# A change to a kernel

A Trainium2 kernel in raw Bass. Each change is traced through the code before it is run; then its result is given, and at the end why.

## The inputs

From the reference program:

~~~python
D_MODEL = 2048
BATCH = 1
SEQ = 256
DEPTH = 2
HEAD_DIM = 128
EPS = 1e-6
NEG = -1e30
NUM_BUCKETS = 32
MAX_DISTANCE = 2048
NSA_HEADS = 8
NSA_GROUPS = 2
NSA_HPG = NSA_HEADS // NSA_GROUPS
NSA_BLOCK = 64
NSA_TOPK = 16
NSA_WINDOW = 512
NSA_QCHUNK = 32
DIL_PAIRS = ((128, 1), (512, 4), (2048, 16))
DIL_GROUPS = 3
DIL_HPG = 4
DIL_HEADS = DIL_GROUPS * DIL_HPG
DIL_QCHUNK = 32
MLA_HEADS = 16
MLA_Q_RANK = 1536
MLA_KV_RANK = 512
MLA_NOPE = 128
MLA_ROPE = 64
MLA_V = 128
MLA_QBLOCK = 128
ROPE_THETA = 10000.0
A_Q = NSA_HEADS * HEAD_DIM
A_KV = 6 * NSA_GROUPS * HEAD_DIM
A_G3 = 3 * NSA_HEADS
A_GATE = NSA_HEADS * HEAD_DIM
B_QKV = 3 * DIL_HEADS * HEAD_DIM
B_GATE = DIL_HPG * HEAD_DIM
EVEN_IN = A_Q + A_KV + A_G3 + A_GATE + B_QKV + B_GATE
EVEN_MIX = A_GATE + B_GATE
ODD_MIX = MLA_HEADS * MLA_V
ODD_IN = MLA_Q_RANK + MLA_KV_RANK + MLA_ROPE + ODD_MIX
kernel_name = "hybrid_nsa_dilated_mla_trunk"
_drawn_inputs = setup_inputs
def setup_inputs(seed: int = 0) -> dict:
    key = jax.random.key(seed)
    ks = jax.random.split(key, 16)
    ne = (DEPTH + 1) // 2
    no = DEPTH // 2
    def nrm(k, shape, scale):
        return jax.random.normal(k, shape, jnp.float32) * scale
    return {
        "x": nrm(ks[0], (BATCH, SEQ, D_MODEL), 1.0),
        "rel_bias": nrm(ks[1], (NUM_BUCKETS, NSA_HEADS + DIL_HEADS), 0.2),
        "norm_w": 1.0 + nrm(ks[2], (DEPTH, D_MODEL), 0.02),
        "final_norm_w": 1.0 + nrm(ks[3], (D_MODEL,), 0.02),
        "ev_w_in": nrm(ks[4], (ne, D_MODEL, EVEN_IN), D_MODEL ** -0.5),
        "nsa_cmp_pos": nrm(ks[5], (ne, 2, NSA_BLOCK, HEAD_DIM), 0.1),
        "nsa_cmp_w1": nrm(ks[6], (ne, 2, NSA_BLOCK * HEAD_DIM, HEAD_DIM), (NSA_BLOCK * HEAD_DIM) ** -0.5),
        "nsa_cmp_w2": nrm(ks[7], (ne, 2, HEAD_DIM, HEAD_DIM), HEAD_DIM ** -0.5),
        "ev_w_out": nrm(ks[8], (ne, EVEN_MIX, D_MODEL), 0.5 * EVEN_MIX ** -0.5),
        "od_w_in": nrm(ks[9], (no, D_MODEL, ODD_IN), D_MODEL ** -0.5),
        "mla_q_norm": 1.0 + nrm(ks[10], (no, MLA_Q_RANK), 0.02),
        "mla_w_qb": nrm(ks[11], (no, MLA_Q_RANK, MLA_HEADS * (MLA_NOPE + MLA_ROPE)), MLA_Q_RANK ** -0.5),
        "mla_kv_norm": 1.0 + nrm(ks[12], (no, MLA_KV_RANK), 0.02),
        "mla_w_kvb": nrm(ks[13], (no, MLA_KV_RANK, MLA_HEADS * (MLA_NOPE + MLA_V)), MLA_KV_RANK ** -0.5),
        "od_w_out": nrm(ks[14], (no, ODD_MIX, D_MODEL), 0.5 * ODD_MIX ** -0.5),
    }
def setup_inputs(seed=0):
    import zlib
    import numpy as np
    out = dict(_drawn_inputs(seed))
    spreads = {}
    factors = {'rel_bias': 5.492,
     'norm_w': 8.0,
     'final_norm_w': 2.941,
     'nsa_cmp_pos': 7.598,
     'mla_q_norm': 8.0,
     'mla_kv_norm': 8.0}
    for name, (base, spread) in spreads.items():
        noise = np.random.default_rng([zlib.crc32(name.encode()), seed]).standard_normal(out[name].shape)
        drawn = base * np.exp(spread * noise) if base else spread * noise
        out[name] = __import__('jax').numpy.asarray(drawn.astype(out[name].dtype))
    for name, factor in factors.items():
        out[name] = (out[name] * factor).astype(out[name].dtype)
    return out
~~~

## The kernel

This version passes the check below. Parts that the changes do not touch are left out, as marked.

~~~python
import math
from contextlib import ExitStack
import numpy as np
import concourse.bass as bass
from concourse import mybir
P = 128
D_MODEL, SEQ, HD = 2048, 256, 128
EPS, NEG = 1e-6, -1e30
NT = SEQ // P
KD = D_MODEL // P
BUCKETS, MAX_DIST = 32, 2048
NSA_HEADS, NSA_GROUPS, NSA_BLOCK = 8, 2, 64
NSA_HPG = NSA_HEADS // NSA_GROUPS
NCMP = SEQ // NSA_BLOCK
DIL = ((128, 1), (512, 4), (2048, 16))
DG, DH = 3, 4
HEADS_B = NSA_HEADS + DG * DH
MH, QR, KVR, NOPE, ROPE, MV = 16, 1536, 512, 128, 64, 128
KQ, KKV = QR // P, KVR // P
EVEN_MIX = NSA_HEADS + DH
PB = 8
PW = PB * P
R = 4
XR = 4
LEAD = R - 1
TW = 3 * P
RRW = 3 * P
N_V, N_DIL = 0, NT * 2 * PB
N_KSW = N_DIL + DH * 16
KSW_ORDER = "k" + "kww" * 7 + "ww"
N_NSA = N_KSW + len(KSW_ORDER)
N_WOE = N_NSA + NSA_HEADS * 4
# ... lines 33 to 39 left out
T_KSW = T_DIL + DH * 8
T_NSA = T_KSW + 4
T_WOE = T_NSA + NSA_HEADS * 2
T_LAT = T_WOE + KD
T_PE = T_LAT + KQ + KKV + 1
T_VM = T_PE + MH // 2
T_MLA = T_VM + 8
T_WOO = T_MLA + MH * 3
MID_WOE, MID_PE = 0, 9
# ... lines 49 to 55 stand in the diff
G_NSA = DH * DG
G_MLA = G_NSA + NSA_HEADS * 3
U_BIAS, U_CBIAS, U_NORM0, U_GATE3, U_GATE3T, U_CMP, U_CMPS, U_CMP2, U_NORM1, U_NORMQ, U_NORMKV, U_NORMF = \
    range(12)
DVE_TURN = {"dil": 4, "nsa": 6, "lat": 4, "mla": 6, "woo": 8}
def ms_count(use):
    return use + 1 - (use > U_CMP)
class Tally:
    def __init__(self, eng, sem):
        self.eng, self.sem, self.base, self.n = eng, sem, 0, 0
    def link(self, ins):
        ins.then_inc(self.sem, 1)
        self.n += 1
        self.eng.wait_ge(self.sem, self.base + self.n)
# ... lines 70 to 75 left out
def trunk(nc, x_in, w_stream, w_gate3, w_cmp2, cmp_pos, table, norms, q_norm, kv_norm,
          onehot, onehot_cmp, row_mask, cmp_mask, cmp_valid, causal, rope_cs, ident_in, sel_in, y_out):
# ... lines 78 to 84 left out
    bias_rows = nc.dram_tensor("bias_rows", (HEADS_B, P, RRW), f32)
    ctx = ExitStack()
    with ctx:
        def sb(name, shape, dt=f32, into=ctx):
            return into.enter_context(nc.sbuf_tensor(name, shape, dt))
        def sem(name):
            return ctx.enter_context(nc.semaphore(name))
        hH, hL = sb("hH", [P, KD, SEQ], f32r), sb("hL", [P, KD, SEQ], f32r)
# ... lines 93 to 106 left out
        ident, ones = sb("ident", [P, P]), sb("ones", [P, P])
        nrm = sb("nrm", [P, 3, KD])
        qn, kvn = sb("qn", [P, KQ]), sb("kvn", [P, KKV])
# ... lines 110 to 115 left out
        sel = sb("sel", [16, 8])
# ... lines 117 to 120 left out
        oneh = sb("oneh", [BUCKETS, RRW], into=start)
        oneh_c = sb("oneh_c", [BUCKETS, NT * NCMP, P], into=start)
# ... lines 123 to 134 left out
        w2 = sb("w2", [P, 2, P], into=even)
        posT = sb("posT", [P, 2, NSA_BLOCK], into=even)
# ... lines 137 to 140 left out
        cbias = sb("cbias", [P, NSA_HEADS, NT * NCMP], into=even)
        cmask = sb("cmask", [P, NT * NCMP], into=even)
        cvalid = sb("cvalid", [P, NT, NCMP], into=even)
        pcmp, pcmp_s = sb("pcmp", [P, NT, NCMP], into=even), sb("pcmp_s", [P, NT, NCMP], into=even)
        pcmpT = sb("pcmpT", [NCMP, SEQ], into=even)
        tab = sb("tab", [BUCKETS, HEADS_B], into=even)
        rmask, rows = sb("rmask", [HEADS_B, RRW], into=even), sb("rows", [HEADS_B, RRW], into=even)
        g3w = sb("g3w", [P, KD, 24], into=even)
# ... lines 149 to 151 left out
        g3s = sb("g3s", [P, NSA_HEADS, NT, 3], into=even)
# ... lines 153 to 156 left out
        probs_o = sb("probs_o", [P, 1, TW], into=odd)
        probsT_o = sb("probsT_o", [P, 1, TW], into=odd)
# ... lines 159 to 162 left out
        cossin, cmask_m = sb("cossin", [P, 2, SEQ], into=odd), sb("cmask_m", [P, TW], into=odd)
        odd.close()
        yw = sb("yw", [P, KD, SEQ])
        PROBS = {"dil": (probs_e, probsT_e), "nsa": (probs_e, probsT_e), "mla": (probs_o, probsT_o)}
        def bank(name, banks=1):
            return ctx.enter_context(nc.psum_tensor(name, [P, banks, 512], f32))
        proj, S, PT, O, MS = bank("proj", 2), bank("S", 3), bank("PT"), bank("O"), bank("MS")
        loaded = [sem(f"piece_loaded{s}") for s in range(R)]
        x_loaded = [sem(f"x_loaded{c}") for c in range(KD // 2)]
        consts_a, consts_b, consts_odd = sem("consts_early"), sem("consts_late"), sem("consts_odd")
        rows_ready = sem("rows_ready")
        rows_stored, bias_loaded = sem("rows_stored"), sem("bias_loaded")
        stored, x_stored = sem("stored"), sem("x_stored")
        xr_loaded = [sem(f"xr_loaded{c}") for c in range(XR)]
        hi_split, lo_split, piece_used = sem("hi_split"), sem("lo_split"), sem("piece_used")
        mid_tile, tile_taken = sem("mid_tile"), sem("tile_taken")
        h_hi, h_lo, g3_hi, g3_lo = sem("h_hi"), sem("h_lo"), sem("g3_hi"), sem("g3_lo")
        x_new, lat_z, lat_hi, lat_lo = sem("x_new"), sem("lat_z"), sem("lat_hi"), sem("lat_lo")
        ms_ready, ms_taken = sem("ms_ready"), sem("ms_taken")
        inv_ready, rfac_ready = sem("inv_ready"), sem("rfac_ready")
        squares, squares_used, acc_ready = sem("squares"), sem("squares_used"), sem("acc_ready")
        scores_ready, logits_ready = sem("scores_ready"), sem("logits_ready")
        exp_ready, probs_ready = sem("exp_ready"), sem("probs_ready")
        pt_ready, pt_taken = sem("pt_ready"), sem("pt_taken")
        out_ready, out_taken = sem("out_ready"), sem("out_taken")
        mix_hi, mix_lo = sem("mix_hi"), sem("mix_lo")
        gz_ready, gt_ready = sem("gz_ready"), sem("gt_ready")
        v_copied, qp_copied = sem("v_copied"), sem("qp_copied")
        kc_hi, kc_lo, csum_ready = sem("kc_hi"), sem("kc_lo"), sem("csum_ready")
        kcp_ready, cz_ready, ct_ready, cs_ready = sem("kcp_ready"), sem("cz_ready"), sem("ct_ready"), sem("cs_ready")
        g3z_ready, g3t_ready, g3c_ready = sem("g3z_ready"), sem("g3t_ready"), sem("g3c_ready")
        rope_z, rope_s = sem("rope_z"), sem("rope_s")
        pool_set, pool_chain, dve_chain = sem("pool_set"), sem("pool_chain"), sem("dve_chain")
        y_ready = sem("y_ready")
        block = ctx.enter_context(nc.Block())
        @block.sync
        def _(sp):
            sp.dma_start(nrm[:], norms).then_inc(consts_a, 16)
            for c in range(KD // 2):
# ... lines 202 to 211 stand in the diff
            last = N_END // R
            with sp.Fori(2, last) as i:
                for s in range(R):
                    sp.wait_ge(lo_split, i * R + (s - R + 1))
                    sp.dma_start(raw[:, s, :],
                                 w_stream[ds(i * R + s, 1)].rearrange("a p n -> p (a n)")).then_inc(loaded[s], 16)
            for s in range(N_END % R):
                sp.wait_ge(lo_split, last * R + s - R + 1)
                sp.dma_start(raw[:, s, :], w_stream[last * R + s]).then_inc(loaded[s], 16)
            for c in range(4):
                sp.wait_ge(y_ready, c + 1)
                sp.dma_start(y_out[:, 4 * c:4 * c + 4, :], yw[:, 4 * c:4 * c + 4, :]).then_inc(stored, 16)
            sp.wait_ge(stored, 64)
        @block.gpsimd
        def _(pool):
# ... lines 227 to 236 left out
            for k in range(BIAS_SETS):
# ... lines 238 to 240 left out
                heads = slice(NSA_HEADS + k, HEADS_B, DH) if k < DH else slice(2 * (k - DH), 2 * (k - DH) + 2)
                src = rows[heads].rearrange("h (a n) -> h a n", a=1)
                pool.dma_start(bias_rows.ap()[heads], src.to_broadcast([src.shape[0], P, RRW])).then_inc(rows_stored, 16)
            def copy_v_dilated(d):
                pool.wait_ge(tile_taken, T_DIL)
                for g in range(DG):
                    src = vt[:, :, ds(d * P + 512 * (g + 1), P)]
# ... lines 248 to 275 left out
            for lo, hi in ((0, KQ), (KQ, KQ + KKV)):
                for c in range(lo, hi):
                    pool.wait_ge(lat_z, c + 1)
                    if c == lo:
                        pool.wait_ge(ms_taken, U_NORM1 + 1 if lo == 0 else U_NORMQ + 1)
# ... lines 281 to 288 left out
            with pool.Fori(0, MH // 2) as i:
                pool.wait_ge(scores_ready, i * 2 + A_MLA)
                pool.wait_ge(tile_taken, T_MLA)
                copy_qpe(i)
                for b in range(2):
                    pool.wait_ge(out_ready, i * 2 + b + A_MLA)
# ... lines 295 to 307 left out
        def _(act):
            def split(n, s, count):
                act.wait_ge(loaded[s], count * 16)
                if not isinstance(n, int) or n >= R:
                    act.wait_ge(piece_used, n - (R - 1))
                act.activation(wH[:, s], raw[:, s], ACT.Copy).then_inc(hi_split, 1)
# ... lines 314 to 322 left out
            def exps(a, kind):
                act.wait_ge(logits_ready, a + 1)
                probs = PROBS[kind][0]
                if kind == "dil":
                    for t in range(NT):
                        v = probs[:, :, 0:P] if t == 0 else probs[:, :, P:TW]
                        e = act.activation(v, v, ACT.Exp, bias=nmx[:, t, 0:1], scale=SC_EVEN,
                                           accum_out=den[:, t, 0:1])
                if kind == "nsa":
                    act.activation(pcmp[:], pcmp[:], ACT.Exp, scale=SC_EVEN)
                if kind in ("nsa", "mla"):
                    for g in range(2 if kind == "nsa" else 1):
                        for t in range(NT):
                            v = probs[:, g, 0:P] if t == 0 else probs[:, g, P:TW]
                            col = g + 1 if kind == "nsa" else 0
                            e = act.activation(v, v, ACT.Exp, bias=nmx[:, t, col:col + 1],
                                               scale=SC_EVEN if kind == "nsa" else SC_MLA,
                                               accum_out=den[:, t, col:col + 1])
                e.then_inc(exp_ready, 1)
            def take_pt(k, g, kind):
                act.wait_ge(pt_ready, k + 1)
# ... lines 344 to 350 stand in the diff
                act.activation(out, mixf[:], ACT.Copy).then_inc(mix_hi, 1)
            def load_bias(a, row0, step, n):
                if not isinstance(a, int) or a > 0:
                    act.wait_ge(logits_ready, a)
                act.wait_ge(rows_stored, 16 * BIAS_SETS if n == 1 else a * 16 + 16)
                for g in range(n):
                    r = row0 + g * step
                    src = bass.AP(bias_rows, r * (P * RRW) + (P - 1), [[RRW - 1, P], [1, SEQ]])
                    act.dma_start(bias[:, g, :], src).then_inc(bias_loaded, 16)
            def slot_ops(j, a, idx, kind, g0):
                if j == 0:
                    gate_tanh(a)
                    exps(a, kind)
                    if kind == "dil" and isinstance(a, int) and a == DH - 1:
                        load_bias(A_NSA, 0, 0, 1)
                if kind == "dil":
                    if 3 <= j <= 5:
                        take_pt(g0 + j - 3, j - 3, kind)
                    if j == 6:
                        mix_high(a, idx)
                if kind == "nsa":
# ... lines 372 to 385 stand in the diff
                act.activation(hH[:, c], xT[:, c], ACT.Copy, scale=nrm[:, 0, c:c + 1]).then_inc(h_hi, 1)
                if c % 2 and c // 2 < R:
                    split_at(c // 2)
            act.wait_ge(consts_b, 16 * CONSTS_B)
            act.activation(g3H[:], g3w[:], ACT.Copy).then_inc(g3_hi, 1)
# ... lines 391 to 399 left out
            for j in range(16):
                split_at(N_DIL + j + LEAD)
                if j == 0:
                    load_bias(0, NSA_HEADS, DH, DG)
                    act.wait_ge(g3z_ready, 1)
                    act.activation(g3t[:], g3z[:], ACT.Tanh, scale=0.5).then_inc(g3t_ready, 1)
            with act.Fori(1, DH) as d:
                for j in range(16):
                    split_in(N_DIL, d, 16, j + LEAD)
                    slot_ops(j, d - 1, d + (NSA_HEADS - 1), "dil", (d - 1) * DG)
                    if j == 0:
                        load_bias(d, d + NSA_HEADS, DH, DG)
            j = 0
            for p, kind in enumerate(KSW_ORDER):
                if p == 0:
                    act.wait_ge(kcp_ready, 1)
                    act.activation(kcHL[:, :, :, 0:8], kcp[:], ACT.Copy).then_inc(kc_hi, 1)
# ... lines 417 to 427 left out
                    slot_ops(j, h + (A_NSA - 1), h - 1, "nsa", (h - 1) * 3 + G_NSA)
# ... lines 429 to 434 left out
                    slot_ops(j, A_MLA - 1, NSA_HEADS - 1, "nsa", G_MLA - 3)
# ... lines 436 to 444 left out
            def latent_pair(n0, i, c0):
                for j in range(4):
# ... lines 447 to 450 left out
                    if j % 2:
                        out = latent_high(i * 2 + c0 + j // 2)
                        act.activation(out, zw[:, j // 2], ACT.Copy).then_inc(lat_hi, 1)
            def root(k, dst):
                act.wait_ge(inv_ready, k)
                act.activation(dst[:], rtmp[:], ACT.Sqrt).then_inc(rfac_ready, 1)
            for j in range(4):
# ... lines 458 to 460 left out
                if j % 2:
                    act.activation(latent_high(j // 2), zw[:, j // 2], ACT.Copy).then_inc(lat_hi, 1)
# ... lines 463 to 465 left out
            for j in range(2 * KKV):
# ... lines 467 to 469 left out
                if j % 2:
                    act.activation(latent_high(KQ + j // 2), zw[:, (j // 2) % 2], ACT.Copy).then_inc(lat_hi, 1)
# ... lines 472 to 495 left out
                            slot_ops(j, i * 2 + (b + A_MLA - 1), i * 2 + (b - 1), "mla", i * 2 + (b + G_MLA - 1))
# ... lines 497 to 501 left out
                slot_ops(j, A_MLA + MH - 1, MH - 1, "mla", G_MLA + MH - 1)
# ... lines 503 to 509 left out
        def _(dve):
# ... lines 511 to 524 left out
            def take_tile(out, t, factor):
                dve.tensor_tensor(out, proj[:, t % 2, 0:SEQ], factor, MUL).then_inc(tile_taken, 1)
# ... lines 527 to 563 left out
            def scale_probs(a, kind, h=None):
# ... lines 565 to 571 left out
                if kind == "nsa":
# ... lines 573 to 578 left out
                    for g in range(2):
                        dve.tensor_scalar(probs[:, g, 0:P], probs[:, g, 0:P], coef[:, 0, g + 1:g + 2], None, MUL)
                        c = dve.tensor_scalar(probs[:, g, P:TW], probs[:, g, P:TW],
                                              coef[:, 1, g + 1:g + 2], None, MUL)
                    c.then_inc(probs_ready, 1)
                if kind == "mla":
                    link(dve.reciprocal(coef[:, :, 0], den[:, :, 0]))
                    dve.tensor_scalar(probs[:, 0, 0:P], probs[:, 0, 0:P], coef[:, 0, 0:1], None, MUL)
                    dve.tensor_scalar(probs[:, 0, P:TW], probs[:, 0, P:TW], coef[:, 1, 0:1], None,
# ... lines 588 to 594 left out
            def mix_low(a, idx):
                dve.wait_ge(mix_hi, a + 1)
                if isinstance(idx, int):
                    hi, lo = mixH[:, idx], mixL[:, idx]
                else:
                    hi = mixH[:, ds(idx, 1), :].rearrange("p a n -> p (a n)")
                    lo = mixL[:, ds(idx, 1), :].rearrange("p a n -> p (a n)")
                dve.tensor_tensor(lo, mixf[:], hi.bitcast(f32), SUB).then_inc(mix_lo, 1)
            def slot_ops(j, a, idx, kind, h=None):
                if j == 0:
                    logits(a, kind, h)
                if j == 1:
                    scale_probs(a, kind, h)
                    gate_silu(a)
                if kind == "dil":
                    if j == 6:
                        mix(a)
                    if j == 7:
# ... lines 613 to 619 stand in the diff
                link(dve.tensor_tensor(rnew[:], rnew[:], rvar[:], MUL))
                link(dve.tensor_scalar(rnew[:], rnew[:], -0.5, 1.5, MUL, ADD))
                link(dve.tensor_tensor(dst[:], dst[:], rnew[:], MUL))
            def take_norm(use, k, n):
                dve.wait_ge(ms_ready, ms_count(use))
                if k > 1:
                    dve.wait_ge(rfac_ready, k - 1)
                if use == U_NORM0:
                    dve.tensor_scalar(rvar[:, SEQ:], S[:, 0:NT, 0], 1.0 / n, EPS, MUL, ADD)
# ... lines 629 to 633 left out
            for c in range(KD):
                dve.wait_ge(h_hi, c + 1)
                dve.scalar_tensor_tensor(hL[:, c], xT[:, c], nrm[:, 0, c:c + 1], hH[:, c].bitcast(f32),
# ... lines 637 to 640 left out
            dve.tensor_tensor(g3L[:], g3w[:], g3H[:].bitcast(f32), SUB).then_inc(g3_lo, 1)
            dve.wait_ge(ms_ready, U_BIAS + 1)
            link(dve.scalar_tensor_tensor(rows[:], MS[0:HEADS_B, 0, 0:RRW], ROOT, rmask[:], MUL, ADD))
            mark(ms_taken)
            mark(rows_ready)
            def take_values(c):
                for t in range(NT):
                    out = (vt[:, t, c * 512:(c + 1) * 512] if isinstance(c, int) else vt[:, t, ds(c * 512, 512)])
                    dve.tensor_scalar(out, proj[:, t, :], rfac[:, SEQ + t:SEQ + t + 1], None,
# ... lines 650 to 715 left out
            for p, kind in enumerate(KSW_ORDER):
                if p == 0:
                    dve.wait_ge(tile_taken, T_KSW)
                    for w in range(2):
                        for g in range(NSA_GROUPS):
                            src = kvc[:, 2 * w + g].rearrange("p (n s) -> p s n", s=NSA_BLOCK)
                            pos = posT[:, w].rearrange("p (s a) -> p s a", a=1).to_broadcast([P, NSA_BLOCK, NCMP])
                            c = dve.tensor_tensor(kcp[:, w, :, g * NCMP:(g + 1) * NCMP], src, pos, ADD)
                    c.then_inc(kcp_ready, 1)
                if kind == "k":
                    slot_ops(j, DH - 1, NSA_HEADS + DH - 1, "dil")
# ... lines 727 to 736 left out
            dve.wait_ge(piece_used, N_NSA)
# ... lines 738 to 747 left out
            def nsa(h, attend):
                for j in range(4):
                    if not attend and j == 3:
                        dve.wait_ge(ms_ready, ms_count(U_CMP2))
                        dve.tensor_copy(kcmp[:], MS[:, 0, 0:8])
                        for g in range(NSA_GROUPS):
# ... lines 754 to 761 stand in the diff
                        dve.wait_ge(piece_used, h * 4 + (N_NSA + j + 1))
                        if j == 1:
# ... lines 764 to 769 stand in the diff
                nsa(h, True)
# ... lines 771 to 779 stand in the diff
                        dve.wait_ge(piece_used, N_WOE + j + 1)
                    else:
                        dve.wait_ge(mid_tile, mid + 1)
                    src = S[:, 1, 0:SEQ] if tile == 2 else proj[:, (T_WOE + tile) % 2, 0:SEQ]
                    xc = xr[:, tile % XR]
                    dve.wait_ge(xr_loaded[tile % XR], 16 * (tile // XR + 1))
                    link(dve.tensor_tensor(xc, xc, src, ADD))
# ... lines 787 to 789 left out
                    dve.scalar_tensor_tensor(hL[:, tile], xc, nrm[:, 1, tile:tile + 1],
                                             hH[:, tile].bitcast(f32), MUL, SUB).then_inc(h_lo, 1)
                    tile += 1
            def latent(c, t, par, weight):
                if not isinstance(c, int) or c >= 2:
                    dve.wait_ge(squares, c + 3)
                link(dve.tensor_tensor(zt[:, par], proj[:, t % 2, 0:SEQ], RF, MUL))
# ... lines 797 to 800 left out
                if isinstance(c, int):
                    hi, lo = latH[:, c], latL[:, c]
                else:
                    hi = latH[:, ds(c, 1), :].rearrange("p a n -> p (a n)")
                    lo = latL[:, ds(c, 1), :].rearrange("p a n -> p (a n)")
                dve.tensor_tensor(lo, zw[:, par], hi.bitcast(f32), SUB).then_inc(lat_lo, 1)
# ... lines 807 to 851 left out
            for j in range(N_VM - N_PE):
                split_at(N_PE + j + LEAD)
                lo, hi = pe_tiles_ending(j)
# ... lines 855 to 874 left out
                            slot_ops(j, i * 2 + (b + A_MLA - 1), i * 2 + (b - 1), "mla")
# ... lines 876 to 905 left out
                slot_ops(j, A_MLA + MH - 1, MH - 1, "mla")
# ... lines 907 to 944 left out
        def _(pe):
            def piece(b, n, s):
                if b % PB == 0:
                    pe.wait_ge(lo_split, n + 1)
                cols = slice((b % PB) * P, (b % PB + 1) * P)
# ... lines 950 to 959 left out
            def tile_part(out, b0, n0, i, per, aH, aL, order, first=True, final=True, ready=None):
                for k, src in enumerate(order):
                    b = b0 + k
                    n = n0 + b // PB
                    if ready is not None:
                        ready(src)
                    WH, WL = piece(b, i * per + n, n % R)
                    stop = final and k == len(order) - 1
                    last = products(out, WH, WL, aH[:, src], aL[:, src], first and k == 0, stop)
                    done(last, b, stop)
            def tile_free(t):
                pe.wait_ge(tile_taken, t - 1)
            def full(t, par, b0, n0, i, per, aH, aL, count, ready=None):
                tile_free(t)
                tile_part(proj[:, par % 2, 0:SEQ], b0, n0, i, per, aH, aL, range(count), ready=ready)
            def values(t, b0, n0, i, per, aH, aL, count, par=0, ready=None, between=None):
                tile_free(t + 1)
                for k in range(count):
                    b = b0 + 4 * k
                    n = n0 + b // PB
                    if ready is not None:
# ... lines 981 to 983 left out
                    s, half = n % R, slice((b % PB) * P, (b % PB + 4) * P)
                    for tt in range(NT):
                        toks = slice(tt * P, (tt + 1) * P)
                        out = proj[:, (par + tt) % 2, :]
                        pe.matmul(out, aH[:, k, toks], wH[:, s, half], start=k == 0, stop=False)
                        pe.matmul(out, aL[:, k, toks], wH[:, s, half], start=False, stop=False)
                        last = pe.matmul(out, aH[:, k, toks], wL[:, s, half], start=False, stop=k == count - 1)
                    if b % PB == 4:
                        last.then_inc(piece_used, 1)
                        if between is not None:
                            between(k // 2)
            def norm_sums(use, k):
                pe.wait_ge(acc_ready, k)
                pe.wait_ge(ms_taken, use)
                pe.matmul(MS[:, 0, 0:SEQ], ones[:], nrm_sum[:], start=True, stop=True)
                for t in range(NT):
                    last = pe.matmul(MS[:, 0, SEQ + t:SEQ + t + 1], nrm_sum[:, t * P:(t + 1) * P],
                                     ones[:, 0:1], start=True, stop=True)
                last.then_inc(ms_ready, 1)
            def start_up(j):
                if j == 1:
                    pe.wait_ge(consts_b, 16 * CONSTS_B)
                    pe.matmul(MS[0:HEADS_B, 0, 0:RRW], tab[:], oneh[:], start=True, stop=True).then_inc(ms_ready, 1)
                if j == 2:
                    pe.wait_ge(ms_taken, U_CBIAS)
                    for tn in range(NT * NCMP):
                        last = pe.matmul(MS[:, 0, tn * 8:tn * 8 + 8], oneh_c[:, tn], tab[:, 0:NSA_HEADS],
                                         start=True, stop=True)
                    last.then_inc(ms_ready, 1)
                if j == 4:
                    pe.wait_ge(ms_taken, U_NORM0)
                    pe.wait_ge(squares_used, 4)
                    for k in range(4):
                        pe.matmul(MS[:, 0, 0:SEQ], ones[:], sq4[:, k], start=k == 0, stop=k == 3)
                        for t in range(NT):
                            last = pe.matmul(S[:, t, 0:1], sq4[:, k, t * P:(t + 1) * P], ones[:, 0:1],
                                             start=k == 0, stop=k == 3)
                    last.then_inc(ms_ready, 1)
                if j == 6:
                    pe.wait_ge(ms_taken, U_GATE3)
                    pe.wait_ge(g3_lo, 1)
                    for k in range(KD):
                        last = products(MS[0:24, 0, 0:SEQ], g3H[:, k], g3L[:, k], hH[:, k], hL[:, k],
                                        k == 0, k == KD - 1)
                    last.then_inc(ms_ready, 1)
                if j == 7:
                    pe.wait_ge(g3c_ready, 1)
                    pe.wait_ge(ms_taken, U_GATE3T)
                    for t in range(NT):
                        last = pe.transpose(MS[:, 0, 24 * t:24 * t + 24], g3c[:, t * P:(t + 1) * P], ident[0:24, 0:24])
                    last.then_inc(ms_ready, 1)
            def score(g, q, k, more=None):
                for t, (lo, hi) in enumerate(((0, P), (P, TW))):
                    last = pe.matmul(S[:, g, lo:hi], q(t), k(hi - lo), start=True, stop=more is None)
                    if more is not None:
                        last = pe.matmul(S[:, g, lo:hi], more[0](t), more[1](hi - lo), start=False, stop=True)
# ... lines 1040 to 1042 left out
            def scores(kind, taken, gg=0, rot=None):
# ... lines 1044 to 1047 left out
                if kind == "nsa":
                    for g in range(2):
                        last = score(g, toks(qa[:])[0], toks(ksw[:, 2 * gg + g])[1])
                    for t in range(NT):
                        last = pe.matmul(S[:, 2, NCMP * t:NCMP * (t + 1)], qa[:, t * P:(t + 1) * P],
                                         kcmp[:, NCMP * gg:NCMP * (gg + 1)], start=True, stop=True)
                if kind == "mla":
                    base = slice(64 * rot, 64 * rot + 64)
# ... lines 1056 to 1069 stand in the diff
                    last = pe.transpose(S[0:NCMP, 2, P * (t + 1):P * (t + 2)], pcmp_s[:, t], ident[:])
                last.then_inc(pt_ready, 1)
            def weigh(kind, k, v0, v1, g, first, final):
                pe.wait_ge(pt_taken, k + 1)
                probsT = PROBS[kind][1]
                pe.matmul(O[:, 0, 0:SEQ], v0, probsT[:, g, 0:SEQ], start=first, stop=False)
                return pe.matmul(O[:, 0, P:SEQ], v1, probsT[:, g, SEQ:TW], start=False, stop=final)
            def slot_ops(j, a, kind, taken, g0, gg=0, rot=None):
                if j == 0:
                    if kind == "mla":
                        pe.wait_ge(qp_copied, rot[1])
                    scores(kind, taken, gg, None if rot is None else rot[0])
                if kind == "dil":
                    if j == 4:
                        if not isinstance(a, int) or a > 0:
                            pe.wait_ge(out_taken, a)
                        pe.wait_ge(v_copied, a + 1)
                    if 4 <= j <= 6:
                        g = j - 4
                        last = weigh(kind, g0 + g, v_cur[:, g, 0], v_cur[:, g, 1], g, g == 0, g == DG - 1)
                        if g == DG - 1:
                            last.then_inc(out_ready, 1)
                    if 3 <= j <= 5:
                        transposes(kind, g0 + j - 3, j - 3, a if j == 3 else None)
                if kind == "nsa":
# ... lines 1095 to 1102 stand in the diff
                        weigh(kind, g0 + 2, vt[:, 0, 256 + gg * P:256 + (gg + 1) * P],
                              vt[:, 1, 256 + gg * P:256 + (gg + 1) * P], 1, False, True).then_inc(out_ready, 1)
                if kind == "mla":
                    if j == 2:
                        transposes(kind, g0, 0, a)
                    if j == 3:
                        pe.wait_ge(out_taken, a)
                        pe.wait_ge(v_copied, a - (A_MLA - DH - 1))
                        weigh(kind, g0, v_head[:, 0], v_head[:, 1], 0, True, True).then_inc(out_ready, 1)
            pe.wait_ge(pool_set, 1)
            for _ in range(WARM):
# ... lines 1114 to 1116 left out
            def first_values():
                for k in range(KD):
# ... lines 1119 to 1122 left out
                    half = slice((b % PB) * P, (b % PB + 4) * P)
                    for tt in range(NT):
                        tk = slice(tt * P, (tt + 1) * P)
                        out = proj[:, tt, :]
                        pe.matmul(out, hH[:, k, tk], wH[:, s, half], start=k == 0, stop=False)
                        pe.matmul(out, hL[:, k, tk], wH[:, s, half], start=False, stop=False)
                        last = pe.matmul(out, hH[:, k, tk], wL[:, s, half], start=False, stop=k == KD - 1)
# ... lines 1130 to 1133 left out
            with pe.Fori(1, 4) as i:
                values(i * 2, 0, N_V, i, PB, hH, hL, KD)
            def dilated(d, attend):
                for t in range(8):
                    for half in range(2):
                        j = 2 * t + half
                        if attend:
                            slot_ops(j, d - 1, "dil", d * 8 + T_DIL, (d - 1) * DG)
                        if half == 0:
                            tile_free(d * 8 + (T_DIL + t))
                        tile_part(proj[:, t % 2, 0:SEQ], 16 * t + 8 * half, N_DIL, d, 16, hH, hL,
                                  range(8 * half, 8 * half + 8), half == 0, half == 1)
# ... lines 1146 to 1149 left out
            for p, kind in enumerate(KSW_ORDER):
                n = N_KSW + p
                if kind == "k":
                    slot_ops(j, DH - 1, "dil", T_KSW, (DH - 1) * DG)
                    t, half = j // 2, j % 2
                    if half == 0:
                        tile_free(T_KSW + t)
                    tile_part(proj[:, t % 2, 0:SEQ], PB * p, N_KSW, 0, 0, hH, hL,
                              range(8 * half, 8 * half + 8), half == 0, half == 1)
# ... lines 1159 to 1166 left out
                    last = pe.matmul(MS[0:16, 0, 256 * w:256 * w + 256], kcHL[:, w, s],
                                     w_hl[:, :, n % R, b * P:(b + 1) * P], start=s == 0, stop=s == NSA_BLOCK - 1)
                last.then_inc(piece_used, 1)
                m += 1
            def nsa(h, gg, attend):
# ... lines 1172 to 1183 stand in the diff
                            for w in range(2):
                                for part in range(2):
                                    last = pe.matmul(MS[:, 0, 8 * w:8 * w + 8], csum[:, w, part], sel[:],
                                                     start=part == 0, stop=part == 1)
                            last.then_inc(ms_ready, 1)
                        if not attend and j == 3:
                            pe.wait_ge(cs_ready, 1)
                            pe.wait_ge(ms_taken, U_CMP2)
                            pe.matmul(MS[:, 0, 0:8], w2[:, 0], cs[:, 0], start=True, stop=True)
                            for g in range(NSA_GROUPS):
                                last = pe.matmul(MS[0:NCMP, 0, P * (g + 1):P * (g + 2)],
                                                 cs[:, 1, NCMP * g:NCMP * (g + 1)], w2[:, 1], start=True, stop=True)
                            last.then_inc(ms_ready, 1)
            nsa(0, 0, False)
            pe.wait_ge(ms_taken, U_CMP2 + 1)
            for gg, (lo, hi) in enumerate(((1, NSA_HPG + 1), (NSA_HPG + 1, NSA_HEADS))):
                with pe.Fori(lo, hi) as h:
                    nsa(h, gg, True)
# ... lines 1202 to 1208 stand in the diff
                    if b in attn_at:
                        slot_ops(attn_at[b], A_MLA - 1, "nsa", T_WOE, G_MLA - 3, NSA_GROUPS - 1)
                    if k == 0 and tile < 2:
                        tile_free(T_WOE + tile)
                    if b == 0:
                        pe.wait_ge(mix_lo, A_MLA - 1)
                    tile_part(woe_outs(tile), b, N_WOE, 0, 0, mixH, mixL, [src], k == 0, False)
                    b += 1
            pe.wait_ge(mix_lo, A_MLA)
            for tile in range(3):
                tile_part(woe_outs(tile), b, N_WOE, 0, 0, mixH, mixL, [NSA_HEADS - 1], False, True)
                b += 1
            for tile in range(3, KD):
                tile_free(T_WOE + tile)
                tile_part(woe_outs(tile), b, N_WOE, 0, 0, mixH, mixL, early + [NSA_HEADS - 1])
# ... lines 1224 to 1226 left out
            full(T_LAT, T_LAT, 0, N_LAT, 0, 0, hH, hL, KD, ready=h2_ready)
            norm_sums(U_NORM1, 1)
            full(T_LAT + 1, T_LAT + 1, KD, N_LAT, 0, 0, hH, hL, KD)
            with pe.Fori(1, KQ // 2) as i:
                for t in range(2):
                    full(i * 2 + (T_LAT + t), T_LAT + t, KD * t, N_LAT, i, 4, hH, hL, KD)
            for c in range(KKV + 1):
                full(T_LAT + KQ + c, T_LAT + KQ + c, KD * (KQ + c), N_LAT, 0, 0, hH, hL, KD)
# ... lines 1235 to 1247 left out
            def mla_pair(i, first):
                for bb in range(2):
                    t0 = T_MLA + 3 * bb
                    attend = not (first and bb == 0)
                    at = 32 * bb
                    def ops(j):
                        if attend:
                            slot_ops(j, i * 2 + (bb + A_MLA - 1), "mla", i * 6 + t0, i * 2 + (bb + G_MLA - 1),
# ... lines 1256 to 1258 left out
                    tile_part(proj[:, t0 % 2, 0:SEQ], at, N_MLA, i, 8, latH, latL, range(KQ))
                    tile_free(i * 6 + (t0 + 1))
                    tile_part(proj[:, (t0 + 1) % 2, 0:SEQ], at + KQ, N_MLA, i, 8, kvH, kvL, range(KKV))
                    ops(2)
                    tile_free(i * 6 + (t0 + 2))
                    tile_part(proj[:, (t0 + 2) % 2, 0:SEQ], at + 16, N_MLA, i, 8, hH, hL, range(8), True, False)
                    ops(3)
                    tile_part(proj[:, (t0 + 2) % 2, 0:SEQ], at + 24, N_MLA, i, 8, hH, hL, range(8, 16), False, True)
# ... lines 1267 to 1272 stand in the diff
                    if b in attn_at:
                        slot_ops(attn_at[b], A_MLA + MH - 1, "mla", T_WOO, G_MLA + MH - 1, rot=(1, MH // 2))
                    if k == 0:
                        tile_free(T_WOO + tile)
                    if b == 0:
                        pe.wait_ge(mix_lo, A_MLA + MH - 1)
                    tile_part(proj[:, (T_WOO + tile) % 2, 0:SEQ], b, N_WOO, 0, 0, mixH, mixL, [k], k == 0, False)
                    b += 1
            pe.wait_ge(mix_lo, A_MLA + MH)
            for tile in range(2):
                tile_part(proj[:, (T_WOO + tile) % 2, 0:SEQ], b, N_WOO, 0, 0, mixH, mixL, [KD - 1], False, True)
# ... lines 1284 to 1301 left out
def _constants():
    f = np.float32
    d = SEQ - 1 - np.arange(RRW)
    onehot = ((_bucket(d)[None, :] == np.arange(BUCKETS)[:, None]) & (d >= 0)[None, :]).astype(f)
    row_mask = np.zeros((HEADS_B, RRW), f)
# ... lines 1307 to 1312 left out
    onehot_cmp = ((_bucket(dist)[None] == np.arange(BUCKETS)[:, None, None, None]) & (dist >= 0)[None])
    onehot_cmp = onehot_cmp.astype(f).reshape(BUCKETS, NT * NCMP, P)
    valid = (dist >= 0).transpose(2, 0, 1)
    cmp_mask = np.where(valid, 0.0, NEG).astype(f).reshape(P, NT * NCMP)
    tri = np.where(np.arange(P)[None, :] <= np.arange(P)[:, None], 0.0, NEG).astype(f)
    causal = np.concatenate([tri, np.zeros((P, P), f), tri], 1)
    half = ROPE // 2
# ... lines 1320 to 1323 left out
    return dict(onehot=onehot, onehot_cmp=onehot_cmp, row_mask=row_mask, cmp_mask=cmp_mask,
                cmp_valid=valid.astype(f), causal=causal, rope_cs=cs, ident_in=np.eye(P, dtype=f),
                sel_in=np.tile(np.eye(8, dtype=f), (2, 1)))
def _stream(ev, evo, od, qb, kvb, odo, w1):
# ... lines 1328 to 1335 left out
    for cols in chunks:
# ... lines 1337 to 1339 left out
    for d in range(DH):
        cols = [qkv_b + (g * DH + d) * P for g in range(DG)]
# ... lines 1342 to 1348 left out
    for kind in KSW_ORDER:
# ... lines 1350 to 1375 left out
    for m in range(MH // 2):
        cols = np.concatenate([np.arange(ROPE) + (2 * m + b) * hq + NOPE for b in range(2)])
# ... lines 1378 to 1403 left out
def kernel(x, rel_bias, norm_w, final_norm_w, ev_w_in, nsa_cmp_pos, nsa_cmp_w1, nsa_cmp_w2,
# ... lines 1405 to 1407 left out
    a = {k: np.asarray(v) for k, v in dict(
        x=x, ev=ev_w_in, evo=ev_w_out, od=od_w_in, qb=mla_w_qb, kvb=mla_w_kvb, odo=od_w_out,
        w1=nsa_cmp_w1, w2=nsa_cmp_w2, pos=nsa_cmp_pos, tab=rel_bias, nw=norm_w, fw=final_norm_w,
        qn=mla_q_norm, kvn=mla_kv_norm).items()}
    arrays = dict(
        x_in=a["x"][0].T.reshape(KD, P, SEQ).transpose(1, 0, 2),
        w_stream=_stream(a["ev"][0], a["evo"][0], a["od"][0], a["qb"][0], a["kvb"][0], a["odo"][0], a["w1"][0]),
        w_gate3=a["ev"][0][:, 2560:2584].reshape(KD, P, 24).transpose(1, 0, 2),
        w_cmp2=a["w2"][0].transpose(1, 0, 2),
        cmp_pos=a["pos"][0].transpose(2, 0, 1),
        table=a["tab"],
        norms=np.concatenate([a["nw"], a["fw"][None]], 0).reshape(3, KD, P).transpose(2, 0, 1),
        q_norm=a["qn"][0].reshape(KQ, P).T,
        kv_norm=a["kvn"][0].reshape(KKV, P).T,
# ... lines 1422 to 1433 left out
~~~

## The check

Each version is built for the chip and then run in the instruction-level simulator with its race detector on. The run must end, and the outputs must be finite and agree with the reference within bounds. A version can fail by a data race, a semaphore race, a deadlock, NaN or inf, wrong values, a read of memory that it has not written, or a refusal by the build. The simulator fills memory that was never written with NaN and refuses most reads of bytes that still belong to an earlier tile. The race detector takes semaphore waits and drains, with what follows from them, as order. Queue order serves between TensorE's matmuls and transposes, except in the row-tile case below; on another engine it does not order a compute instruction's write after an earlier compute instruction's read, whatever the distance. It also counts as data races, when nothing orders them, two engines on one PSUM bank and 32-partition quadrant, reads included; two matmuls from different row tiles of one tiling mode into one bank and quadrant; and two Pool instructions in which different Q7 cores both read or both write the same 16 partitions, the cores being counted from each operand's start partition. A wait on an engine's compute instruction covers its earlier compute instructions. Most reads of SBUF or PSUM bytes last written under another tensor's name are refused, padding included.

## Change 1, to the kernel above

~~~diff
--- before.py
+++ after.py
@@ -49,7 +49,7 @@
 MID_MLA = MID_PE + MH // 4
 MID_WOO = MID_MLA + MH
 CONSTS_B = 13
-WARM = 24
+WARM = 20
 BIAS_SETS = DH + NSA_HEADS // 2
 A_NSA = DH
 A_MLA = A_NSA + NSA_HEADS
@@ -202,10 +202,6 @@
                 sp.dma_start(xT[:, 2 * c:2 * c + 2, :], x_in[:, 2 * c:2 * c + 2, :]).then_inc(x_loaded[c], 16)
                 if c < R:
                     sp.dma_start(raw[:, c, :], w_stream[c]).then_inc(loaded[c], 16)
-            for dst, src in ((tab, table), (oneh, onehot), (oneh_c, onehot_cmp), (rmask, row_mask),
-                             (cmask, cmp_mask), (cvalid, cmp_valid), (g3w, w_gate3), (ident, ident_in),
-                             (posT, cmp_pos), (w2, w_cmp2), (qn, q_norm), (kvn, kv_norm), (sel, sel_in)):
-                sp.dma_start(dst[:], src).then_inc(consts_b, 16)
             for s in range(R):
                 sp.wait_ge(lo_split, s + 1)
                 sp.dma_start(raw[:, s, :], w_stream[R + s]).then_inc(loaded[s], 16)
@@ -344,7 +340,8 @@
                 if kind == "cmp":
                     act.activation(pcmpT[:], S[0:NCMP, 2, P:P + SEQ], ACT.Copy).then_inc(pt_taken, 1)
                 else:
-                    act.activation(PROBS[kind][1][:, g], PT[:, 0, 0:TW], ACT.Copy).then_inc(pt_taken, 1)
+                    src = S[:, 0, 0:TW] if kind == "nsa" and g == 1 else PT[:, 0, 0:TW]
+                    act.activation(PROBS[kind][1][:, g], src, ACT.Copy).then_inc(pt_taken, 1)
             def mix_high(a, idx):
                 act.wait_ge(out_taken, a + 1)
                 out = mixH[:, idx] if isinstance(idx, int) else mixH[:, ds(idx, 1), :].rearrange("p a n -> p (a n)")
@@ -372,14 +369,18 @@
                     if j == 2:
                         take_pt(g0, 0, kind)
                         take_pt(g0 + 1, 0, "cmp")
+                        take_pt(g0 + 2, 1, kind)
                     if j == 3:
-                        take_pt(g0 + 2, 1, kind)
                         mix_high(a, idx)
                 if kind == "mla":
                     if j == 2:
                         take_pt(g0, 0, kind)
                     if j == 3:
                         mix_high(a, idx)
+            for dst, src in ((tab, table), (oneh, onehot), (oneh_c, onehot_cmp), (rmask, row_mask),
+                             (cmask, cmp_mask), (cvalid, cmp_valid), (g3w, w_gate3), (ident, ident_in),
+                             (posT, cmp_pos), (w2, w_cmp2), (qn, q_norm), (kvn, kv_norm), (sel, sel_in)):
+                act.dma_start(dst[:], src).then_inc(consts_b, 16)
             act.wait_ge(consts_a, 16)
             for c in range(KD):
                 act.wait_ge(x_loaded[c // 2], 16)
@@ -613,7 +614,8 @@
                         mix_low(a, idx)
                 elif j == 3:
                     mix(a)
-                    mix_low(a, idx)
+                    if kind == "mla":
+                        mix_low(a, idx)
             def refine(dst, k):
                 dve.wait_ge(rfac_ready, k)
                 link(dve.tensor_tensor(rnew[:], dst[:], dst[:], MUL))
@@ -754,8 +756,11 @@
                             c = dve.tensor_copy(vcmp[:, g], MS[0:NCMP, 0, P * (g + 1):P * (g + 2)])
                         c.then_inc(ms_taken, 1)
                     if attend:
-                        slot_ops(j, h + (A_NSA - 1), h - 1, "nsa", h - 1)
+                        if j < 3:
+                            slot_ops(j, h + (A_NSA - 1), h - 1, "nsa", h - 1)
                         split_in(N_NSA, h, 4, j + LEAD)
+                        if j == 3:
+                            slot_ops(j, h + (A_NSA - 1), h - 1, "nsa", h - 1)
                     else:
                         split_at(N_NSA + j + LEAD)
                     if j % 2:
@@ -764,6 +769,8 @@
                             take_tile(qa[:], 0, RF)
                         else:
                             take_gate(1)
+                            if attend:
+                                mix_low(h + (A_NSA - 1), h - 1)
             nsa(0, False)
             with dve.Fori(1, NSA_HEADS) as h:
                 chain.turn(h - 1, DVE_TURN["nsa"])
@@ -771,9 +778,12 @@
             chain.leave(NSA_HEADS - 1)
             tile = 0
             for j in range(KD * EVEN_MIX // PB):
-                if j < 4:
+                if j < 3:
                     slot_ops(j, A_MLA - 1, NSA_HEADS - 1, "nsa", NSA_HEADS - 1)
                 split_at(N_WOE + j + LEAD)
+                if j == 3:
+                    slot_ops(j, A_MLA - 1, NSA_HEADS - 1, "nsa", NSA_HEADS - 1)
+                    mix_low(A_MLA - 1, NSA_HEADS - 1)
                 while tile < KD and woe_end(tile) < (j + 1) * PB:
                     mid = woe_mid(tile)
                     if mid is None:
@@ -1056,14 +1066,14 @@
                     last = score(0, toks(qm[:])[0], toks(km[:])[1],
                                  (toks(qpc[base])[0], toks(kpe[base])[1]))
                 last.then_inc(scores_ready, 1)
-            def transposes(kind, k, g, a=None):
+            def transposes(kind, k, g, a=None, out=PT):
                 if a is not None:
                     pe.wait_ge(probs_ready, a + 1)
-                if not isinstance(k, int) or k > 0:
+                if out is PT and (not isinstance(k, int) or k > 0):
                     pe.wait_ge(pt_taken, k)
                 for c in range(3):
                     cols = slice(c * P, (c + 1) * P)
-                    last = pe.transpose(PT[:, 0, cols], PROBS[kind][0][:, g, cols], ident[:])
+                    last = pe.transpose(out[:, 0, cols], PROBS[kind][0][:, g, cols], ident[:])
                 last.then_inc(pt_ready, 1)
             def cmp_transposes(k):
                 for t in range(NT):
@@ -1095,8 +1105,8 @@
                     if j == 2:
                         transposes(kind, g0, 0, a)
                         cmp_transposes(g0 + 1)
+                        transposes(kind, g0 + 2, 1, out=S)
                     if j == 3:
-                        transposes(kind, g0 + 2, 1)
                         pe.wait_ge(out_taken, a)
                         weigh(kind, g0, vt[:, 0, gg * P:(gg + 1) * P], vt[:, 1, gg * P:(gg + 1) * P], 0, True, False)
                         pe.matmul(O[:, 0, 0:SEQ], vcmp[:, gg], pcmpT[:], start=False, stop=False)
@@ -1172,12 +1182,18 @@
                 for t in range(2):
                     for half in range(2):
                         j = 2 * t + half
-                        if attend:
-                            slot_ops(j, h + (A_NSA - 1), "nsa", h * 2 + T_NSA, (h - 1) * 3 + G_NSA, gg)
+                        at = {2: 4, 3: 3}.get(j, 0)
                         if half == 0:
+                            if j == 0 and attend:
+                                slot_ops(0, h + (A_NSA - 1), "nsa", h * 2 + T_NSA, (h - 1) * 3 + G_NSA, gg)
                             tile_free(h * 2 + (T_NSA + t))
-                        tile_part(proj[:, t % 2, 0:SEQ], 16 * t + 8 * half, N_NSA, h, 4, hH, hL,
-                                  range(8 * half, 8 * half + 8), half == 0, half == 1)
+                        for lo, hi in ((0, at), (at, 8)):
+                            if lo == at and attend and j >= 2:
+                                slot_ops(j, h + (A_NSA - 1), "nsa", h * 2 + T_NSA, (h - 1) * 3 + G_NSA, gg)
+                            if lo < hi:
+                                tile_part(proj[:, t % 2, 0:SEQ], 8 * j + lo, N_NSA, h, 4, hH, hL,
+                                          range(8 * half + lo, 8 * half + hi), half == 0 and lo == 0,
+                                          half == 1 and hi == 8)
                         if not attend and j == 1:
                             pe.wait_ge(csum_ready, 1)
                             pe.wait_ge(ms_taken, U_CMPS)
@@ -1202,7 +1218,7 @@
             def woe_outs(tile):
                 return S[:, 1, 0:SEQ] if tile == 2 else proj[:, (T_WOE + tile) % 2, 0:SEQ]
             early = list(range(NSA_HEADS, EVEN_MIX)) + list(range(NSA_HEADS - 1))
-            attn_at = {0: 0, 16: 2, 24: 3}
+            attn_at = {0: 0, 20: 2, 27: 3}
             b = 0
             for tile in range(3):
                 for k, src in enumerate(early):
@@ -1267,6 +1283,7 @@
             mla_pair(0, True)
             with pe.Fori(1, MH // 2) as i:
                 mla_pair(i, False)
+            attn_at = {0: 0, 16: 2, 24: 3}
             b = 0
             for tile in range(2):
                 for k in range(KD - 1):
~~~

### Trace

1. The hunks, in the diff's order.
- `WARM` 24 to 20: number of warm-up matmuls.
- sync: thirteen constant loads on `consts_b` leave the SP queue.
- ACT `take_pt`: for nsa with g == 1 the source is `S[:, 0, 0:TW]` (S bank 0), not PT; destination `probsT_e[:, 1]`, semaphore `pt_taken`.
- ACT slot_ops: the take `g0 + 2` moves from j == 3 to j == 2; the thirteen loads are issued from ACT.
- DVE slot_ops: nsa no longer calls `mix_low` here; mla does.
- DVE `nsa`: at j == 3 the split precedes slot_ops, and `mix_low` follows `take_gate(1)`.
- DVE output projection: at j == 3 the split precedes slot_ops too, and `mix_low` follows slot_ops.
- PE `transposes`: parameter `out`, and no `pt_taken` wait when `out` is S.
- PE slot_ops nsa: third transpose at j == 2 into S bank 0; j == 3 loses it.
- PE `nsa`: each piece is divided at 4 (j = 2) or 3 (j = 3), with slot_ops in the middle.
- PE `attn_at`: 0, 20, 27 in the even part, and 0, 16, 24 set again before the odd part.

2. Constant loads. Does the count still match? The list holds tab, oneh, oneh_c, rmask, cmask, cvalid, g3w, ident, posT, w2, qn, kvn, sel: thirteen, and `CONSTS_B = 13`. Waits are for `16 * CONSTS_B`, the full total, so no partial count is read. The Trainium skill's "DMA: Bandwidth & Descriptors" page makes a DMA issued from ACT an HWDGE one like SP's, with plain copies legal. ACT issues them before its own `act.wait_ge(consts_b, ...)`, so it does not wait on work it has yet to issue. Closed. `WARM` changes only a repeat count in its printed loop header; the loop body is left out.

3. Divided pieces on PE. For j = 2, h = 1: at = 4; the calls use b = 16..19, sources 0..3, then b = 20..23, sources 4..7. For j = 3: at = 3; b = 24..26 with sources 8..10, then b = 27..31 with 11..15. Start is true only for `half == 0 and lo == 0`; stop only at `half == 1 and hi == 8`. For j = 0, 1: at = 0, the empty part is skipped, and b = 0..7, 8..15. The `piece` wait occurs at b % 8 == 0, always in the first part. Accumulation lies in a proj bank, while transposes go to PT and S and weighing to O, so no open group loses its bits. Closed by `if lo < hi` and the flag expressions.

4. S bank 0 as a transpose target. Is it still read by DVE? The transposes run after `pe.wait_ge(probs_ready, a + 1)` in the first call of j == 2. DVE increments probs_ready in `scale_probs`, after `logits` in its queue, and that wait covers DVE's earlier reads of S. Who holds bank 0 next? ACT reads it in the take numbered g0 + 2, raising `pt_taken` to g0 + 3. The final `weigh(kind, g0 + 2, ...)` waits for g0 + 3 before the next head's `scores` writes bank 0. Closed.

5. PT reuse without the old wait. Head h = 1 has g0 = 12: `transposes(kind, 12, 0, a)` waits `pt_taken >= 12`. The next head's first PT write waits for 15. PT is therefore free each time. ACT's takes follow PE's order 12, 13 (cmp), 14, so `pt_ready` 13, 14, 15 match. Closed.

6. `probsT_e[:, 1]`. ACT overwrites it at j == 2 of the next head after `pt_ready >= k + 1`, which a transpose queued behind the last weigh on PE raises. That wait covers the earlier reads. Closed.

7. The removed wait. The old j == 3 began with `transposes(kind, g0 + 2, 1)`, which executed `pe.wait_ge(pt_taken, g0 + 2)`. What else used it? The printed j == 3 is now:
`pe.wait_ge(out_taken, a)`
`weigh(kind, g0, ...)`, which does `pe.wait_ge(pt_taken, g0 + 1)`
`pe.matmul(O[:, 0, 0:SEQ], vcmp[:, gg], pcmpT[:], start=False, stop=False)`
then `weigh(kind, g0 + 2, ...)`, which waits for g0 + 3.
`pcmpT` is written by ACT in `take_pt(g0 + 1, 0, "cmp")`: `act.activation(pcmpT[:], S[0:NCMP, 2, P:P + SEQ], ACT.Copy).then_inc(pt_taken, 1)`. This increment brings `pt_taken` to g0 + 2. For h = 1: first take gives 13, the pcmpT copy gives 14, the last gives 15. The pcmpT matmul stands behind a wait for 13 only; the wait for 15 comes after it.

8. Does another wait between cover the copy? `out_taken >= a` is raised by DVE's mix of the previous head, before this head's takes. Between slot 2 and slot 3 PE runs the second part of piece 2 (no `piece` wait) and then b = 24, where `piece` waits `lo_split >= 4h + N_NSA + 4`. With `LEAD = 3`, DVE splits that piece, number N_NSA + 4h + 3, in its slot j = 0 (`split_in(N_NSA, h, 4, j + LEAD)`), and the DVE lo split needs only the ACT hi split of that piece. That hi split falls a slot schedule earlier: ACT may split a piece once its ring slot is free (`piece_used, n - (R - 1)`, here piece N_NSA + 4h - 1 used), and ACT's nsa loop has the same slot structure, its exact lines being left out. `tile_free` for t = 1 sits before slot 2, so before the cmp transpose. It cannot follow a copy that depends on a later PE instruction.

9. Could ACT's hi split of that piece lie after the copy, in lines left out? DVE's slot 0 split must finish before DVE's slot 1 `scale_probs(a)`, which raises `probs_ready` for this head. The PE cmp transpose waits for that, and the ACT copy waits for the transpose. So the DVE split of piece 3 precedes the copy on any layout of ACT's lines, and `lo_split` gives no cover.

10. The output-projection trip, A_MLA - 1: slot 3 at b = 27. At b = 24 the piece is N_WOE + 3, split by DVE at j = 0 (`split_at(N_WOE + j + LEAD)`), before `scale_probs` at j = 1. Tile 2 starts at b = 22 without a `tile_free`; bank 1 was last read by logits, before the b = 20 probs wait. The same pcmpT gap exists.

11. DVE order at j == 3. The split needs `hi_split`, which needs pieces through 4h + 2 used; PE finishes these before slot 3. mix then waits for out_ready. `mix_low` waits `mix_hi >= a + 1`, which ACT raises after `out_taken`. In the loop it stands behind `take_gate(1)`, which needs PE's piece 3, and nothing printed in piece 3 needs `mix_lo`. In the projection, `mix_lo >= A_MLA` is awaited only after b = 32, and piece 3 ends at b = 31. No cycle appears in the printed lines.

12. Weighing. The single certain fault is the read of `pcmpT` by TensorE with no order after ACT's write. It occurs from the first attended head, h = 1, on every schedule for a detector that counts waits. Timing may often leave the copy finished, as PE runs seven b-steps between, but that is not order. The forecast is a data race on pcmpT, met at the first nsa head.

Verdict before the run: it fails with a data race (chance of passing: 4 in 100).

### Result

The version failed with a data race.

~~~text
RaceCondition: Single-core race (core 0)
READ(pcmpT) without proper synchronization with prior op WRITE(pcmpT) which is Activation instruction #214, but this READ is only synchronized with Activation instructions through #213.
Prior Instruction I-1106 : ACT Activation wait:S[pt_ready]>=R[Activation_tmp_1103] out=[dt.float32@pcmpT_set:[[256, 4], [1, 256]]] in=[dt.float32@S_set+1152:[[1536, 4], [1, 256]], 0, 1, 0] func=ActivationFunctionType.Copy  update:S[pt_taken]++1
Current Instruction I-5231 :  PE Matmult out=[dt.float32@O_set:[[512, 128], [1, 256]]] in=[dt.float32@pcmpT_set:[[256, 4], [1, 256]], dt.float32@vcmp_set:[[256, 4], [1, 128]]] start_tensor_calc=False stop_tensor_calc=False tile_size=(32, 128) tile_position=(0, 0) 
~~~

## Trying a fix

Steps 7 to 9 found this fault. The write is the `pcmpT` copy that raises `pt_taken` to `g0 + 2`; the PE read is ordered only through Activation #213, one short of #214. A wait for `g0 + 2` before the matmul supplies the missing order.

~~~diff
--- before.py
+++ after.py
@@ -1110,4 +1110,5 @@
                         pe.wait_ge(out_taken, a)
                         weigh(kind, g0, vt[:, 0, gg * P:(gg + 1) * P], vt[:, 1, gg * P:(gg + 1) * P], 0, True, False)
+                        pe.wait_ge(pt_taken, g0 + 2)
                         pe.matmul(O[:, 0, 0:SEQ], vcmp[:, gg], pcmpT[:], start=False, stop=False)
                         weigh(kind, g0 + 2, vt[:, 0, 256 + gg * P:256 + (gg + 1) * P],
~~~

For h = 1 the wait is for 14, which the `pcmpT` copy itself raises, and both the loop and the output projection run this line. ACT needs no later PE work for that copy, so no cycle arises, and its third increment follows the counted ones in order. The remaining risk is a hidden fault: ACT must likely split before `slot_ops` at j == 3, since DVE now awaits that split before its mix, and those ACT lines are left out. Chance of passing: 87 in 100.

The patched version passed the check.

The run confirms the added wait as a cure: it awaits the increment of the `pcmpT` write itself, and the moved transpose, divided pieces and late `mix_low` all stay. No needed overlap is given up, and no other place to mend shows. The ACT order at j == 3 was a guess at left-out lines; no deadlock arose. The other hunks passed only together, and the patched version was not run on a chip.

## Why change 1 failed

The deciding rule, from the Trainium skill's architecture page, is that engines are ordered only through semaphores. Before the change, the third transpose's own wait, `pe.wait_ge(pt_taken, k)` with k = g0 + 2, stood at the head of j == 3 and so covered the `pcmpT` matmul as well. A chip could read an old or partial `pcmpT`: seven b-steps of other PE work stand between, but they are not order.

The trace in hindsight. The forecast was right, and by the real cause. Step 7 decided it, by asking what else the removed wait served. Steps 8 and 9 ruled out cover from `out_taken`, `tile_free` and `lo_split`; step 8 touched ACT's left-out loop lines, but step 9 freed the argument from them.

Step 10's gap at the output projection is the same `slot_ops` line, so the added wait covers it too. The patched version keeps the divided pieces, S bank 0 as transpose target, the reuse of `probsT_e[:, 1]` and the later `mix_low`, and it passed, which agrees with steps 3, 4, 6 and 11 without testing any of them alone.

To carry over. When a helper call that contains a semaphore wait is moved earlier or made to skip that wait, list every later access, read or write, that relied on the count, on the same engine or on another through its later signals, here the `pcmpT` matmul needing g0 + 2. Check that a remaining wait before each one orders it after the work it needs, by that count or through another semaphore.
